# A change to a kernel

A Trainium2 kernel in Tile. Each change is traced through the code before it is run; then its result is given, and at the end why.

## The inputs

From the reference program:

~~~python
D_MODEL = 1024
BATCH = 1
SEQ = 1024
DEPTH = 2
N_MIXERS = 2
N_HGRN_LAYERS = (DEPTH + 1) // 2
N_MLA_LAYERS = DEPTH // 2
RMS_EPS = 1e-6
HGRN_EXPAND = 128
HGRN_HEADS = D_MODEL // HGRN_EXPAND
HGRN_VDIM = D_MODEL // HGRN_HEADS
HGRN_CHUNK = 64
MLA_HEADS = D_MODEL // 128
MLA_NOPE = 128
MLA_ROPE = 64
MLA_QK_HEAD = MLA_NOPE + MLA_ROPE
MLA_V_HEAD = 128
MLA_Q_LORA = D_MODEL // 4
MLA_KV_LORA = D_MODEL // 4
ROPE_THETA = 10000.0
Q_BLOCK = 128
D_FF = 2816
FFN_CONV = 3
kernel_name = "hybrid_hgrn2_mla_convffn_trunk"
_drawn_inputs = setup_inputs
def setup_inputs(seed: int = 0) -> dict:
    key = jax.random.key(seed)
    ks = iter(jax.random.split(key, 32))
    def nrm(shape, scale):
        return jax.random.normal(next(ks), shape, jnp.float32) * scale
    def gain(shape):
        return 1.0 + 0.02 * jax.random.normal(next(ks), shape, jnp.float32)
    D = D_MODEL
    x = jax.random.normal(next(ks), (BATCH, SEQ, D), jnp.float32)
    offsets = jax.random.randint(next(ks), (BATCH, 1), 0, 4096, dtype=jnp.int32)
    positions = offsets + jnp.arange(SEQ, dtype=jnp.int32)[None, :]
    return {
        "x": x,
        "positions": positions,
        "norm_mix": gain((DEPTH, D)),
        "norm_ffn": gain((DEPTH, D)),
        "hgrn_w_in": nrm((N_HGRN_LAYERS, D, 4 * D), D ** -0.5),
        "hgrn_lower_bounds": nrm((N_HGRN_LAYERS, HGRN_HEADS * HGRN_EXPAND), 0.1),
        "hgrn_out_norm": gain((N_HGRN_LAYERS, HGRN_VDIM)),
        "hgrn_w_out": nrm((N_HGRN_LAYERS, D, D), D ** -0.5),
        "mla_w_in": nrm((N_MLA_LAYERS, D, MLA_Q_LORA + MLA_KV_LORA + MLA_ROPE), D ** -0.5),
        "mla_q_a_norm": gain((N_MLA_LAYERS, MLA_Q_LORA)),
        "mla_w_q_up": nrm((N_MLA_LAYERS, MLA_Q_LORA, MLA_HEADS * MLA_QK_HEAD), MLA_Q_LORA ** -0.5),
        "mla_kv_a_norm": gain((N_MLA_LAYERS, MLA_KV_LORA)),
        "mla_w_kv_up": nrm((N_MLA_LAYERS, MLA_KV_LORA, MLA_HEADS * (MLA_NOPE + MLA_V_HEAD)), MLA_KV_LORA ** -0.5),
        "mla_q_norm": gain((N_MLA_LAYERS, MLA_QK_HEAD)),
        "mla_k_norm": gain((N_MLA_LAYERS, MLA_QK_HEAD)),
        "mla_w_out": nrm((N_MLA_LAYERS, MLA_HEADS * MLA_V_HEAD, D), (MLA_HEADS * MLA_V_HEAD) ** -0.5),
        "ffn_w_up": nrm((DEPTH, D, 2 * D_FF), D ** -0.5),
        "ffn_conv_w": nrm((DEPTH, FFN_CONV, 2 * D_FF), FFN_CONV ** -0.5),
        "ffn_conv_b": nrm((DEPTH, 2 * D_FF), 0.01),
        "ffn_w_down": nrm((DEPTH, D_FF, D), D_FF ** -0.5),
    }
def setup_inputs(seed=0):
    import zlib
    import numpy as np
    out = dict(_drawn_inputs(seed))
    spreads = {}
    factors = {'norm_mix': 2.998,
     'norm_ffn': 3.091,
     'hgrn_out_norm': 4.29,
     'mla_q_a_norm': 8.0,
     'mla_kv_a_norm': 8.0,
     'mla_q_norm': 8.0,
     'mla_k_norm': 8.0,
     'ffn_conv_b': 6.061}
    for name, (base, spread) in spreads.items():
        noise = np.random.default_rng([zlib.crc32(name.encode()), seed]).standard_normal(out[name].shape)
        drawn = base * np.exp(spread * noise) if base else spread * noise
        out[name] = __import__('jax').numpy.asarray(drawn.astype(out[name].dtype))
    for name, factor in factors.items():
        out[name] = (out[name] * factor).astype(out[name].dtype)
    return out
~~~

## The kernel

This version passes the check below. Parts that the changes do not touch are left out, as marked.

~~~python
from contextlib import ExitStack
import numpy as np
import concourse.bass as bass
import concourse.tile as tile
from concourse import mybir
from concourse.masks import make_identity
from concourse._compat import with_exitstack
F32 = mybir.dt.float32
F32R = mybir.dt.float32r
BF16 = mybir.dt.bfloat16
I32 = mybir.dt.int32
U8 = mybir.dt.uint8
AF = mybir.ActivationFunctionType
ALU = mybir.AluOpType
AX = mybir.AxisListType
PSUM = bass.MemoryType.PSUM
P = 128
D = 1024
S = 1024
HF = 512
KD = D // P
HEADS = 8
DFF = 2816
NFF = DFF // P
EPS = 1e-6
ROPE = 64
QK = 192
LEVELS = (1, 2, 4, 8, 16, 32)
PC = {}
# ... lines 30 to 34 left out
NPC = _n
NEG = -1e30
MAGIC = 12582912.0
RSQRT_SEED = float(np.float32(6.245059016440429e18))
def _parts(value, bits, n):
    out = []
    rest = np.longdouble(value)
    for _ in range(n):
        e = int(np.floor(np.log2(float(rest))))
        unit = np.longdouble(2.0) ** (e - bits + 1)
        p = np.floor(rest / unit) * unit
        out.append(float(p))
        rest = rest - p
    return out
@with_exitstack
def trunk_kernel(ctx: ExitStack, tc: tile.TileContext, x, pos, par, gout, cst, msk, w_hin, w_hout,
# ... lines 51 to 53 left out
    const = ctx.enter_context(tc.tile_pool(name="const", bufs=1))
    xpool = ctx.enter_context(tc.tile_pool(name="xpool", bufs=1))
    hpool = ctx.enter_context(tc.tile_pool(name="hpool", bufs=1))
    wpool = ctx.enter_context(tc.tile_pool(name="wpool", bufs=3))
    tpool = ctx.enter_context(tc.tile_pool(name="tpool", bufs=2))
    psg = ctx.enter_context(tc.tile_pool(name="psg", bufs=2, space=PSUM))
    def ps_mm():
        return psg.tile([P, HF], F32, tag="mm", name="ps_mm")
    def ps_misc(tag="misc"):
        return psg.tile([P, HF], F32, tag=tag, name="ps_misc", bufs=1 if tag == "misc" else 2)
    def ps_wo():
        return psg.tile([P, HF], F32, tag="wo", name="ps_wo")
    xflat = [xpool.tile([P, KD * HF], F32, tag=f"x{hf}", name=f"x{hf}") for hf in range(2)]
    xt = [t.rearrange("p (k n) -> p k n", k=KD) for t in xflat]
    xs = nc.dram_tensor("x_spill", (2, P, KD, HF), F32).ap()
    acts = nc.dram_tensor("act_spill", (NFF, P, S), F32).ap()
    def fetch_w(src):
        raw = wpool.tile([P, 1024], F32, tag="wraw", name="wraw", bufs=2)
        nc.sync.dma_start(out=raw, in_=src)
        return raw
    prm = const.tile([P, NPC], F32, name="prm")
    nc.sync.dma_start(out=prm, in_=par)
    first = []
    for k in range(0, KD, 2):
        nc.sync.dma_start(out=xt[0][:, k:k + 2, :], in_=x[0][:, k:k + 2, :])
        if k < 4:
            first.append(fetch_w(w_hin[8 - 4 * k]))
    ident = const.tile([P, P], F32, name="ident")
    make_identity(nc, ident)
    ones = const.tile([P, 2], F32, name="ones")
    pool.memset(ones, 1.0)
    ones_r = const.tile([P, P], F32R, name="ones_r")
    pool.memset(ones_r.bitcast(F32), 1.0)
    identb = const.tile([P, P], BF16, name="identb")
    make_identity(nc, identb)
    cmask = const.tile([P, P], BF16, name="cmask")
# ... lines 90 to 92 left out
    fold = const.tile([P, 2, 64], F32, name="fold")
# ... lines 94 to 97 left out
    cs = const.tile([P, 4], F32, name="cs")
    masks = const.tile([P, len(LEVELS), 64], U8, name="masks")
    rope_t = const.tile([P, 2, HF], F32, name="rope_t")
    def pcol(name, i):
        c = PC[name] + i
        return prm[:, c:c + 1]
    def split(src, hi, lo, lo_eng=pool, hi_eng=act):
        if hi_eng is act:
            act.copy(out=hi, in_=src)
        else:
            dve.tensor_copy(out=hi, in_=src)
        lo_eng.tensor_tensor(out=lo, in0=src, in1=hi.bitcast(F32), op=ALU.subtract)
    def load_w(src, tag="w", wp=None, bufs=3, eng=pool):
        lo_eng = dve if first else eng
        raw = first.pop(0) if first else fetch_w(src)
        hi = (wp or wpool).tile([P, 1024], F32R, tag=tag + "hi", name="whi", bufs=bufs)
        lo = (wp or wpool).tile([P, 1024], F32R, tag=tag + "lo", name="wlo", bufs=bufs)
        split(raw, hi, lo, lo_eng=lo_eng)
        return hi, lo
    def v3(ap, a):
        return ap.rearrange("p (a b) -> p a b", a=a)
    def acc3(ps, steps):
        n = len(steps)
        for i, (lh, ll, rh, rl) in enumerate(steps):
            pe.matmul(ps, lhsT=lh, rhs=rh, start=(i == 0), stop=False)
            pe.matmul(ps, lhsT=lh, rhs=rl, start=False, stop=False)
            pe.matmul(ps, lhsT=ll, rhs=rh, start=False, stop=(i == n - 1))
    def rsqrt(v, y, z):
        dve.tensor_scalar(out=y.bitcast(I32), in0=v.bitcast(I32), scalar1=1, scalar2=0x3fffffff,
                          op0=ALU.logical_shift_right, op1=ALU.bitwise_xor)
        dve.tensor_scalar(out=y, in0=y, scalar1=RSQRT_SEED, scalar2=None, op0=ALU.mult)
        for _ in range(3):
            dve.tensor_tensor(out=z, in0=y, in1=y, op=ALU.mult)
            dve.scalar_tensor_tensor(out=z, in0=z, scalar=-0.5, in1=v, op0=ALU.mult, op1=ALU.mult)
            dve.scalar_tensor_tensor(out=y, in0=z, scalar=1.5, in1=y, op0=ALU.add, op1=ALU.mult)
    def token_sums(groups, tag="misc"):
        ps = ps_misc(tag)
        n = 4 * len(groups)
        for gi, sqs in enumerate(groups):
            for t in range(4):
                c = 2 * (4 * gi + t)
                for i, sq in enumerate(sqs):
                    pe.matmul(ps[:, c:c + 2], lhsT=sq[:, t * P:(t + 1) * P], rhs=ones[0:sq.shape[0], 0:2],
                              start=(i == 0), stop=(i == len(sqs) - 1))
        return ps[:, 0:2 * n].rearrange("p (t two) -> p t two", two=2)[:, :, 0]
    def token_rstd(groups, n, extra=None, tag="misc", name="st_y", vname="st_v"):
        sums = token_sums(groups, tag)
        w = 4 * len(groups)
        v = tpool.tile([P, w], F32, tag=vname, name="st_v", bufs=2 if vname == "st_v" else 1)
        y = tpool.tile([P, w], F32, tag=name, name="st_y", bufs=2 if name == "st_y" else 1)
        z = tpool.tile([P, w], F32, tag="st_z", name="st_z")
        if extra is None:
            dve.tensor_scalar(out=v, in0=sums, scalar1=1.0 / n, scalar2=EPS, op0=ALU.mult, op1=ALU.add)
        else:
            dve.scalar_tensor_tensor(out=v, in0=sums, scalar=1.0 / n, in1=extra, op0=ALU.mult, op1=ALU.add)
        rsqrt(v, y, z)
        return (y, v) if vname != "st_v" else y
    def diag(y, lo_eng):
        yh = tpool.tile([P, 4], F32R, tag="yh", name="yh")
        yl = tpool.tile([P, 4], F32, tag="yl", name="yl")
        dve.tensor_copy(out=yh, in_=y)
        dve.tensor_tensor(out=yl, in0=y, in1=yh.bitcast(F32), op=ALU.subtract)
        dg = tpool.tile([P, 2, 4, P], F32R, tag="diag", name="dg", bufs=1)
        for i, (eng, src) in enumerate(((dve, yh.bitcast(F32)), (lo_eng, yl))):
            eng.tensor_tensor(out=dg[:, i], in0=ident[:, None, :].broadcast_to([P, 4, P]),
                              in1=src[:, :, None].broadcast_to([P, 4, P]), op=ALU.mult)
        return dg
    def bcast(y, tag="misc", lo_eng=pool):
        dg = diag(y, lo_eng)
        ps = ps_misc(tag)
        for i in range(2):
            pe.matmul(ps, lhsT=ones_r, rhs=dg[:, i].rearrange("p a b -> p (a b)"), start=(i == 0), stop=(i == 1))
        return ps
    def token_scale(hf):
        acc = tpool.tile([P, HF], F32, tag="acc", name="acc", bufs=1)
        acc2 = tpool.tile([P, 2 * HF], F32, tag="diag", name="acc2", bufs=1)[:, 0:HF]
        act.activation(out=acc2, in_=xt[hf][:, 0, :], func=AF.Square)
        for k in range(1, KD):
            if k == 4:
                act.activation(out=acc, in_=xt[hf][:, k, :], func=AF.Square)
                continue
            sq = tpool.tile([P, HF], F32, tag="sq", name="sq")
            act.activation(out=sq, in_=xt[hf][:, k, :], func=AF.Square)
            if k < 4:
                pool.tensor_tensor(out=acc2, in0=acc2, in1=sq, op=ALU.add)
            else:
                dve.tensor_tensor(out=acc, in0=acc, in1=sq, op=ALU.add)
        dve.tensor_tensor(out=acc, in0=acc, in1=acc2, op=ALU.add)
        return token_rstd([[acc]], D, name=f"y{hf}", vname=f"v{hf}")
    def spread_scale(hf, y, lo_eng=pool):
        rb = tpool.tile([P, HF], F32, tag=f"rb{hf}", name="rb", bufs=1)
        act.copy(out=rb, in_=bcast(y, lo_eng=lo_eng))
        return rb
    def norm_x(hf, which, layer, spread=True, lo_eng=pool):
        hh = hpool.tile([P, KD, HF], F32R, tag=f"hh{hf}", name="hh")
        hl = hpool.tile([P, KD, HF], F32R, tag=f"hl{hf}", name="hl")
        for k in range(KD):
            xk, gain = xt[hf][:, k, :], pcol(which, 8 * layer + k)
            act.activation(out=hh[:, k, :], in_=xk, func=AF.Identity, scale=gain)
            dve.scalar_tensor_tensor(out=hl[:, k, :], in0=xk, scalar=gain, in1=hh[:, k, :].bitcast(F32),
                                     op0=ALU.mult, op1=ALU.subtract)
        y, v = token_scale(hf)
        if not spread:
            return hh, hl, y, v
        return hh, hl, spread_scale(hf, y, lo_eng), y
    KH = KD // 2
    LO, HI = slice(0, KH), slice(KH, KD)
    def normalize(hf, layer):
        nc.sync.dma_start(out=xs[hf], in_=xt[hf])
        rb = spread_scale(hf, token_scale(hf)[0], dve)
        for k in (0, 4, 1, 5, 2, 6, 3, 7):
            xk = xt[hf][:, k, :]
            dve.scalar_tensor_tensor(out=xk, in0=xk, scalar=pcol("ffn", 8 * layer + k), in1=rb,
                                     op0=ALU.mult, op1=ALU.mult)
    def operand(src, wp, tag):
        t = wp.tile([P, 2, KH, HF], F32R, tag=tag, name="bop", bufs=1)
        split(src, t[:, 0], t[:, 1], lo_eng=dve)
        return t
    def first_half(layer):
        normalize(0, layer)
        return [operand(xt[0][:, LO, :], hpool, "hh0"), operand(xt[0][:, HI, :], hpool, "hl0")]
    def second_half(layer, ep):
        normalize(1, layer)
        b11, b12, b21, b22 = xt[0][:, LO, :], xt[1][:, LO, :], xt[0][:, HI, :], xt[1][:, HI, :]
        f2 = ep.tile([P, KH, HF], F32, tag="e2", name="f2")
        def diff(o, a, b):
            dve.tensor_tensor(out=o, in0=a, in1=b, op=ALU.subtract)
        diff(b11, b12, b11)
        diff(f2, b22, b11)
        t2 = operand(f2, hpool, "hh1")
        t1 = operand(b11, hpool, "hl1")
        diff(b12, b22, b12)
        t3 = operand(b12, ep, "e0")
        r22 = operand(b22, ep, "e1")
        diff(b21, b21, f2)
        t4 = operand(b21, ep, "e2")
        return t1, t2, t3, t4, r22
    def add_x(hf, d, ps):
        dve.tensor_tensor(out=xt[hf][:, d, :], in0=xt[hf][:, d, :], in1=ps, op=ALU.add)
    def hgrn(layer, h):
        with ExitStack() as st:
            tp = st.enter_context(tc.tile_pool(name="g_t", bufs=2))
            early = st.enter_context(tc.tile_pool(name="g_e", bufs=2))
            wv = st.enter_context(tc.tile_pool(name="g_wv", bufs=1))
            wop = st.enter_context(tc.tile_pool(name="g_wo", bufs=2))
            ps = st.enter_context(tc.tile_pool(name="g_ps", bufs=1, space=PSUM))
            lbv = pslice = prm[:, PC["lb"]:PC["lb"] + HEADS]
            sm = [wv.tile([P, HEADS], F32, tag=f"lb{i}", name=f"lb{i}") for i in range(5)]
# ... lines 246 to 253 left out
            def weights(hd):
                wf = load_w(w_hin[8 + hd])
                wq = load_w(w_hin[hd])
                vgh = wv.tile([P, KD, 2 * P], F32R, tag="vgh", name="vgh")
                vgl = wv.tile([P, KD, 2 * P], F32R, tag="vgl", name="vgl")
                for i, src in enumerate((w_hin[16 + hd], w_hin[24 + hd])):
                    raw = vg_first.pop(0) if vg_first else fetch_w(src)
                    split(v3(raw, KD), vgh[:, :, i * P:(i + 1) * P], vgl[:, :, i * P:(i + 1) * P],
                          lo_eng=dve if vg_first else pool)
                wts[hd] = wf, wq, vgh, vgl
            def project(hd, hf, bank=ps_mm):
                wf, wq, vgh, vgl = wts[hd]
                hh, hl, rb, y = h[hf]
                def proj(w):
                    p = bank()
                    acc3(p, [(w[0][:, k * P:(k + 1) * P], w[1][:, k * P:(k + 1) * P], hh[:, k, :], hl[:, k, :])
                             for k in range(KD)])
                    return p
                pf = proj(wf)
                Fg = early.tile([P, HF], F32, tag="F", name="Fg")
                K = tp.tile([P, HF], F32, tag="K", name="K")
                dve.tensor_tensor(out=Fg, in0=pf, in1=rb, op=ALU.mult)
                act.activation(out=K, in_=Fg, func=AF.Sigmoid, scale=-1.0)
                act.activation(out=Fg, in_=Fg, func=AF.Sigmoid)
                pool.tensor_scalar(out=Fg, in0=Fg, scalar1=oml[:, hd:hd + 1], scalar2=lb[:, hd:hd + 1],
                                   op0=ALU.mult, op1=ALU.add)
                pool.tensor_scalar(out=K, in0=K, scalar1=oml[:, hd:hd + 1], scalar2=0.0, op0=ALU.mult, op1=ALU.add)
                pq = proj(wq)
                q = early.tile([P, HF], F32, tag="q", name="q", bufs=1)
                Q = tp.tile([P, HF], F32, tag="Q", name="Q")
                dve.tensor_tensor(out=q, in0=pq, in1=rb, op=ALU.mult)
                act.activation(out=Q, in_=q, func=AF.Sigmoid)
                dve.tensor_tensor(out=q, in0=q, in1=Q, op=ALU.mult)
                dve.tensor_tensor(out=Q, in0=q, in1=Fg, op=ALU.mult)
                v = tp.tile([P, 4, P], F32, tag="v", name="v")
                g = tp.tile([P, 4, P], F32, tag="g", name="g", bufs=3)
                for tt in range(2):
                    pv = ps_mm()
                    for t2 in range(2):
                        t = 2 * tt + t2
                        ts_ = slice(t * P, (t + 1) * P)
                        acc3(pv[:, t2 * 256:(t2 + 1) * 256],
                             [(hh[:, k, ts_], hl[:, k, ts_], vgh[:, k, :], vgl[:, k, :]) for k in range(KD)])
                    p3 = v3(pv, 2)
                    for t2 in range(2):
                        t = 2 * tt + t2
                        yt = y[:, t:t + 1]
                        act.activation(out=v[:, t, :], in_=p3[:, t2, 0:P], func=AF.Identity, scale=yt)
                        act.activation(out=g[:, t, :], in_=p3[:, t2, P:2 * P], func=AF.Sigmoid, scale=yt)
                        dve.scalar_tensor_tensor(out=g[:, t, :], in0=p3[:, t2, P:2 * P], scalar=yt, in1=g[:, t, :],
                                                 op0=ALU.mult, op1=ALU.mult)
                pool.tensor_tensor(out=g, in0=g, in1=goutb[:, None, :].broadcast_to([P, 4, P]), op=ALU.mult)
                return Fg, K, q, Q, v, g
            def recur(hd, hf, prj, state):
                Fg, K, q, Q, v, g = prj
                def scores(qq):
                    sc = ps.tile([P, 4, 64], F32, tag="sc", name="sc", bufs=2)
                    for c in range(4):
                        for b in range(2):
                            sl = slice(c * P + b * 64, c * P + b * 64 + 64)
                            pe.matmul(sc[b * 64:b * 64 + 64, c, :], lhsT=K[:, sl], rhs=qq[:, sl], start=True, stop=True)
                    return sc
                SD = tp.tile([P, 4, 64], F32, tag="SD", name="SD", bufs=1)
                dve.tensor_tensor(out=SD, in0=scores(q), in1=fold[:, None, 0:64].broadcast_to([P, 4, 64]), op=ALU.mult)
                def scale(tot, m):
                    nb = HF // (2 * m)
                    tv = tot.rearrange("p (b two) -> p b two", two=2)
                    Qv = Q.rearrange("p (b two m) -> p b two m", two=2, m=m)
                    Kv = K.rearrange("p (b two m) -> p b two m", two=2, m=m)
                    dve.tensor_tensor(out=Qv[:, :, 1, :], in0=Qv[:, :, 1, :],
                                      in1=tv[:, :, 0:1].broadcast_to([P, nb, m]), op=ALU.mult)
                    pool.tensor_tensor(out=Kv[:, :, 0, :], in0=Kv[:, :, 0, :],
                                       in1=tv[:, :, 1:2].broadcast_to([P, nb, m]), op=ALU.mult)
                    nt = tp.tile([P, nb], F32, tag=f"tot{m}", name=f"tot{m}", bufs=2 if m == 64 else 1)
                    dve.tensor_tensor(out=nt, in0=tv[:, :, 0], in1=tv[:, :, 1], op=ALU.mult)
                    return nt
# ... lines 330 to 334 left out
                sc = ps.tile([P, 4, 64], F32, tag="sc", name="sc64", bufs=2)
# ... lines 336 to 338 left out
                ST = tp.tile([P, 4, P], F32, tag="ST", name="ST", bufs=1)
# ... lines 340 to 344 left out
                pT = ps.tile([P, 4, P], F32, tag="sc", name="pT", bufs=2)
# ... lines 346 to 349 left out
                po = ps.tile([P, 4, P], F32, tag="o", name="po")
                ss = tp.tile([P, 4], F32, tag="ss", name="ss")
                junk = tp.tile([P, P], F32, tag="junk", name="junk", bufs=1)
                for c in range(4):
# ... lines 354 to 357 left out
                    if not (hf == 1 and c == 3):
                        pu = ps.tile([P, P], F32, tag="sc", name="pu", bufs=2)
                        pe.matmul(pu, lhsT=kT[:, c, :], rhs=v[:, c, :], start=True, stop=True)
                        ns = tp.tile([P, P], F32, tag=f"state{hd % 2}", name="state")
# ... lines 362 to 369 left out
                y = tp.tile([P, 4], F32, tag="oy", name="oy")
                z = tp.tile([P, 4], F32, tag="oz", name="oz")
# ... lines 372 to 377 left out
            def flip(g):
                pT2 = ps_misc().rearrange("p (a b) -> p a b", a=4)
                for c in range(4):
                    pe.transpose(pT2[:, c, :], g[:, c, :], ident)
                oh = tp.tile([P, HF], F32R, tag="oh", name="oh")
                ol = tp.tile([P, HF], F32R, tag="ol", name="ol")
                split(pT2.rearrange("p a b -> p (a b)"), oh, ol, lo_eng=dve)
                return oh, ol
            def wout(hf, wo, oh, ol):
                for d in range(KD):
                    p = ps_wo()
                    acc3(p, [(wo[0][:, d * P:(d + 1) * P], wo[1][:, d * P:(d + 1) * P], oh, ol)])
                    add_x(hf, d, p)
# ... lines 391 to 393 left out
            for i, tag in enumerate(("hh1", "hl1")):
                raw = hpool.tile([P, 1024], F32, tag=tag, name="vgraw", padded_shape=[P, KD * HF])
# ... lines 396 to 399 left out
            goutb = wv.tile([P, P], F32, tag="goutb", name="goutb")
            nc.sync.dma_start(out=goutb, in_=gout.partition_broadcast(P))
            nc.sync.dma_start(out=cs, in_=cst)
            mstage = tp.tile([P, len(LEVELS), 64], F32, tag="ST", name="mstage", bufs=1)
# ... lines 404 to 408 left out
            for i, (hd, hf) in enumerate(units):
                if hf == 0:
                    wos[hd] = load_w(w_hout[hd], "wo", wop, 2)
                late = [(pend[0], pend[1], *flip(pend[2]))] if i else []
                g, states[hd] = recur(hd, hf, prj, states.get(hd))
                for w in late:
                    wout(*w)
                pend = (hf, wos[hd], g)
                if i + 1 < len(units):
                    if units[i + 1][0] != hd:
                        weights(units[i + 1][0])
                    prj = project(*units[i + 1])
                if i + 2 == len(units):
                    h2 = first_half(layer)
            wout(pend[0], pend[1], *flip(pend[2]))
            return h2
    def rope_table(tp):
# ... lines 426 to 428 left out
        for hf in range(2):
            pi = tp.tile([P, HF], I32, tag="u", name="pi", bufs=1)
            nc.sync.dma_start(out=pi, in_=pos[hf * HF:(hf + 1) * HF].partition_broadcast(P))
            a = tp.tile([P, HF], F32, tag="y0", name="ang", bufs=1)
            kf = tp.tile([P, HF], F32, tag="y1", name="kf", bufs=1)
# ... lines 434 to 445 left out
    def mla(h):
        with ExitStack() as st:
            tp = st.enter_context(tc.tile_pool(name="m_t", bufs=2))
            mp = st.enter_context(tc.tile_pool(name="m_c", bufs=1))
            pp_ = st.enter_context(tc.tile_pool(name="m_p", bufs=3))
            ps = st.enter_context(tc.tile_pool(name="m_ps", bufs=1, space=PSUM))
            krot = tp.tile([P, 2, HF], F32, tag="krot", name="krot", bufs=1)
            ckv = mp.tile([P, 2, 2, S], F32R, tag="ckv", name="ckv")
            krs = mp.tile([P, 2, 4], F32, tag="krs", name="krs")
            vc = mp.tile([P, 2, 4], F32, tag="vc", name="vc")
            rc = mp.tile([P, 2, 4], F32, tag="rc", name="rc")
            vq = mp.tile([P, 2, 4], F32, tag="vq", name="vq")
            def ps_s():
                return ps.tile([P, HF], F32, tag="s", name="sp", bufs=3)
            def cproj(w, hf, bank=ps_mm):
                p = bank()
                hh, hl = h[hf][:2]
                acc3(p, [(w[0][:, k * P:(k + 1) * P], w[1][:, k * P:(k + 1) * P], hh[:, k, :], hl[:, k, :])
                         for k in range(KD)])
                return p
            def clora(w, dst, gname, hf, v, bank=ps_mm):
# ... lines 467 to 471 left out
                for i, p in enumerate(ps_):
# ... lines 473 to 476 left out
                    sq = (tpool.tile([P, HF], F32, tag="sq", name="csq") if dst is not ckv and hf else
                          tpool.tile([P, HF], F32, tag=f"rb{i}", name="csq", bufs=1))
# ... lines 479 to 486 left out
            def ropek(w, hf):
                p = cproj(w, hf)
                y = h[hf][2]
                kr = tpool.tile([P, HF], F32, tag="acc", name="kr", bufs=1)
                dve.scalar_tensor_tensor(out=kr, in0=p, scalar=pcol("kt", 0), in1=rope_t[:, hf, :],
                                         op0=ALU.mult, op1=ALU.mult)
                sq = tpool.tile([P, HF], F32, tag="sq", name="krsq")
# ... lines 494 to 496 left out
                dve.scalar_tensor_tensor(out=k4, in0=token_sums([[sq[0:64, :]]], tag="wo"), scalar=1.0 / QK, in1=k4,
                                         op0=ALU.mult, op1=ALU.mult)
# ... lines 499 to 502 left out
            def rootc(hf):
                y, v4, r4 = h[hf][2], vc[:, hf, :], rc[:, hf, :]
                z = tpool.tile([P, 8], F32, tag="st_z", name="cz")[:, 0:4]
                rsqrt(v4, r4, z)
                dve.tensor_tensor(out=z, in0=v4, in1=r4, op=ALU.mult)
                dve.tensor_tensor(out=z, in0=z, in1=y, op=ALU.mult)
                dve.tensor_tensor(out=krot[:, hf, :], in0=krot[:, hf, :], in1=bcast(z, tag="wo"), op=ALU.mult)
            def cq_tile():
                return hpool.tile([P, 2, 2, S], F32R, tag="hl0", name="cq")
            wts = {}
            def weights(pr):
                wts["q", pr] = [v3(t, 2).rearrange("p k (h c) -> p k h c", h=2) for t in load_w(w_qup[pr])]
                wts["kv", pr] = [v3(t, 2).rearrange("p k (h c) -> p k h c", h=2) for t in load_w(w_kvup[pr])]
            def lora(w, c, hd, c0, hf):
                p = ps_mm()
                sl = slice(hf * HF, (hf + 1) * HF)
                acc3(p, [(w[0][:, k, hd % 2, c0:c0 + P], w[1][:, k, hd % 2, c0:c0 + P], c[:, 0, k, sl], c[:, 1, k, sl])
                         for k in range(2)])
                return p
            def kproj(hd):
                kgs, sqs = [], []
                for hf in range(2):
                    p = lora(wts["kv", hd // 2], ckv, hd, 0, hf)
                    sq = tpool.tile([P, HF], F32, tag="sq", name="ksq")
                    act.activation(out=sq, in_=p, func=AF.Square)
                    kg = tpool.tile([P, HF], F32, tag=f"rb{hf}", name="kg", bufs=1)
                    act.activation(out=kg, in_=p, func=AF.Identity, scale=pcol("kn", 0))
                    kgs.append(kg)
                    sqs.append([sq])
                return kgs, token_rstd(sqs, QK, krs.rearrange("p a b -> p (a b)"), tag="wo")
            def knorm(hd, kgs, y):
                kk = hpool.tile([P, 4, S], F32R, tag=f"hh{hd % 2}", name="kk")
                for hf in range(2):
                    sl = slice(hf * HF, (hf + 1) * HF)
                    rb = bcast(y[:, 4 * hf:4 * hf + 4], tag="wo")
                    kg = kgs[hf]
                    dve.tensor_tensor(out=kg, in0=kg, in1=rb, op=ALU.mult)
                    split(kg, kk[:, 0, sl], kk[:, 1, sl], lo_eng=dve)
                    kt = tpool.tile([P, HF], F32, tag="acc", name="kt", bufs=1)
                    dve.tensor_tensor(out=kt, in0=krot[:, hf, :], in1=rb, op=ALU.mult)
                    split(kt, kk[:, 2, sl], kk[:, 3, sl])
                return kk
            def qproj(hd, hf):
                qq = tp.tile([P, 3, HF], F32R, tag="q", name="qq")
                pn = lora(wts["q", hd // 2], cq, hd, 0, hf)
                pt = lora(wts["q", hd // 2], cq, hd, P, hf)
                sq = tpool.tile([P, HF], F32, tag="sq", name="qsq")
                act.activation(out=sq, in_=pn, func=AF.Square)
                sq2 = tpool.tile([P, HF], F32, tag="sq", name="qsq2")
                act.activation(out=sq2[0:64, :], in_=pt[0:64, :], func=AF.Square)
                pool.tensor_tensor(out=sq[0:64, :], in0=sq[0:64, :], in1=sq2[0:64, :], op=ALU.add)
                y = token_rstd([[sq]], QK, vq[:, hf, :], tag="wo")
                rq = tp.tile([P, 4], F32, tag="rq", name="rq")
                dve.tensor_scalar(out=rq, in0=y, scalar1=float(QK ** -0.5), scalar2=None, op0=ALU.mult)
                act.activation(out=qq[:, 0, :], in_=pn, func=AF.Identity, scale=pcol("qn", 0))
                dve.scalar_tensor_tensor(out=qq[:, 1, :], in0=pn, scalar=pcol("qn", 0),
                                         in1=qq[:, 0, :].bitcast(F32), op0=ALU.mult, op1=ALU.subtract)
                qt = tp.tile([P, 2, HF], F32, tag="qt", name="qt", bufs=1)
                for i in range(2):
                    rows = slice(64 * i, 64 * i + 64)
                    dve.scalar_tensor_tensor(out=qt[0:64, i, :], in0=pt[rows, :], scalar=pcol("qt", 0)[rows],
                                             in1=rope_t[rows, hf, :], op0=ALU.mult, op1=ALU.mult)
                rot = qt[0:64, 0, :]
                pool.tensor_tensor(out=rot, in0=rot, in1=qt[0:64, 1, :], op=ALU.add)
                act.copy(out=qq[0:64, 2, :], in_=rot)
                pool.tensor_tensor(out=qq[64:P, 2, :], in0=rot, in1=qq[0:64, 2, :].bitcast(F32), op=ALU.subtract)
                return qq, rq
            def vproj(pr):
                vv = hpool.tile([P, 8, 2, 256], F32R, tag="hl1", name="vv")
# ... lines 572 to 586 left out
            def attend(hd, b, kk, vv, qq, rq, oh, ol):
                pts = []
                for j in (2 * b, 2 * b + 1):
# ... lines 590 to 593 left out
                    mx = tp.tile([P, 2], F32, tag="mx", name="mx")
# ... lines 595 to 607 left out
                    nb = tp.tile([P, 1], F32, tag="nb", name="nb")
# ... lines 609 to 612 left out
                    pp = pp_.tile([P, S], F32, tag="p", name="pp")
                    sm = tp.tile([P, 2], F32, tag="sm", name="sm")
# ... lines 615 to 624 left out
                for i in range(b + 1):
# ... lines 626 to 631 left out
                    th = tp.tile([P, 4 * P], F32R, tag="pth", name="th")
                    tl = tp.tile([P, 4 * P], F32R, tag="ptl", name="tl")
# ... lines 634 to 646 left out
                split(po, oh[:, sl], ol[:, sl], lo_eng=dve)
            def wout(hf, wo, o):
                for d in range(KD):
                    p = ps_mm()
                    acc3(p, [(wo[0][:, d * P:(d + 1) * P], wo[1][:, d * P:(d + 1) * P], o[0], o[1])])
                    add_x(hf, d, p)
            def otile():
                return (tp.tile([P, HF], F32R, tag="oh", name="oh"), tp.tile([P, HF], F32R, tag="ol", name="ol"))
# ... lines 655 to 658 left out
            wq.append([pp_.tile([P, S], F32R, tag="p", name="wcq") for _ in range(2)])
# ... lines 660 to 677 left out
            for hd in range(HEADS):
                more = hd + 1 < HEADS
                if more and hd % 2 == 1:
                    weights((hd + 1) // 2)
                o0 = otile()
                attend(hd, 0, kk, vv, *q0, *o0)
                if late:
                    wout(*late)
                wo = load_w(w_mout[hd], "wo", tp, 1)
                if more:
                    kp = kproj(hd + 1)
                attend(hd, 1, kk, vv, *q0, *o0)
                if more:
                    q0 = qproj(hd + 1, 0)
                o1 = otile()
                attend(hd, 2, kk, vv, *q1, *o1)
                wout(0, wo, o0)
                if more:
                    kk2 = knorm(hd + 1, *kp)
                attend(hd, 3, kk, vv, *q1, *o1)
                if not more:
                    h2 = first_half(1)
                late = (1, wo, o1)
                if more:
                    kk = kk2
                    q1 = qproj(hd + 1, 1)
                    if hd % 2 == 1:
                        vv = vproj((hd + 1) // 2)
            wout(*late)
            return h2
    def ffn(layer, h):
        with ExitStack() as st:
            wfp = st.enter_context(tc.tile_pool(name="f_w", bufs=1))
            fps = st.enter_context(tc.tile_pool(name="f_ps", bufs=3, space=PSUM))
            def ps_up():
                return fps.tile([P, HF], F32, tag="up", name="ps_up")
            up_phase(layer, h, wfp, ps_up)
            return down_phase(layer, wfp, ps_up)
    def up_phase(layer, h, wfp, ps_up):
        with ExitStack() as st:
            ep = st.enter_context(tc.tile_pool(name="f_e", bufs=1))
            b11, b21 = h
            us, ys = [[t[:, i * S:(i + 1) * S] for i in range(4)] for t in xflat]
            def combos(j):
                g = fetch_w(w_up[layer][j])
                u = fetch_w(w_up[layer][NFF + j])
                a11, a12, a21, a22 = g[:, 0:HF], g[:, HF:S], u[:, 0:HF], u[:, HF:S]
                def pair(tag="wc", wp=wfp, bufs=3):
                    return [wp.tile([P, S], F32R, tag=tag + x, name="w" + x, bufs=bufs) for x in ("hi", "lo")]
                t1 = pair("w", wpool, 3)
                split(g, *t1, lo_eng=dve)
                t4 = [x[:, 0:HF] for x in pair("w", wpool, 3)]
                split(a22, *t4, lo_eng=dve)
                for o, p, q, op in ((a22, a21, a22, ALU.add), (a21, a11, a21, ALU.subtract),
                                    (a11, a22, a11, ALU.subtract), (a12, a12, a11, ALU.subtract)):
                    dve.tensor_tensor(out=o, in0=p, in1=q, op=op)
                t2 = pair()
                split(g, *t2, lo_eng=dve)
                t3 = pair()
                split(u, *t3, lo_eng=dve)
                def half(t, i):
                    return [x[:, i * HF:(i + 1) * HF] for x in t]
                return dict(a11=half(t1, 0), a12=half(t1, 1), s2=half(t2, 0), s4=half(t2, 1), s3=half(t3, 0),
                            s1=half(t3, 1), a22=t4)
            def product(p, a, b, first=True):
                for k in range(KH):
                    ks = slice(k * P, (k + 1) * P)
                    for n, (l, r) in enumerate(((0, 0), (0, 1), (1, 0))):
                        pe.matmul(p, lhsT=a[l][:, ks], rhs=b[:, r, k, :], start=first and k == 0 and n == 0,
                                  stop=k == KH - 1 and n == 2, skip_group_check=not first)
            def cw(i, ff):
                return pcol("cw", (layer * 3 + i) * 44 + ff)
            def conv(ff, u, y):
                act.activation(out=y, in_=u, func=AF.Identity, scale=cw(2, ff),
                               bias=pcol("cb", layer * 44 + ff))
                for i in (1, 2):
                    dve.scalar_tensor_tensor(out=y[:, i:S], in0=u[:, 0:S - i], scalar=cw(2 - i, ff), in1=y[:, i:S],
                                             op0=ALU.mult, op1=ALU.add)
            def add(dst, p):
                dve.tensor_tensor(out=dst, in0=dst, in1=p, op=ALU.add)
            L, R = slice(0, HF), slice(HF, S)
            ts = {}
            def start(j):
                c = combos(j)
                ug, uu = us[2 * (j % 2)], us[2 * (j % 2) + 1]
                c.update(ug=ug, uu=uu, yb=ps_mm(), wb=ps_wo())
                product(c["yb"], c["a11"], b11)
                product(c["wb"], c["a12"], b21)
                return c
            def opened(c):
                act.copy(out=c["ug"][:, L], in_=c["yb"])
                add(c["ug"][:, L], c["wb"])
            def tail(j, c):
                product(c["zb"], c["a22"], t4, False)
                add(c["uu"][:, L], c["zb"])
                y = ys[2 * (j % 2) + 1]
                conv(NFF + j, c["uu"], y)
                yg = c["yg"]
                dve.tensor_tensor(out=yg, in0=yg, in1=y, op=ALU.mult)
                nc.sync.dma_start(out=acts[j], in_=yg)
            def middle(j, c, prev):
                product(c["yb"], c["s2"], t2, False)
                act.copy(out=c["uu"][:, L], in_=c["yb"])
                if prev is not None:
                    tail(j - 1, prev)
                product(c["yb"], c["s1"], t1, False)
                act.copy(out=c["uu"][:, R], in_=c["yb"])
                c["zb"] = ps_up()
                product(c["zb"], c["s3"], t3)
                add(c["uu"][:, R], c["zb"])
                product(c["yb"], c["s4"], r22, False)
                act.copy(out=c["ug"][:, R], in_=c["yb"])
                yg = ys[2 * (j % 2)]
                conv(j, c["ug"], yg)
                act.activation(out=yg, in_=yg, func=AF.Silu)
                c["yg"] = yg
            c0, c1 = start(0), start(1)
            t1, t2, t3, t4, r22 = second_half(layer, ep)
            opened(c0)
            opened(c1)
            middle(0, c0, None)
            middle(1, c1, c0)
            prev = c1
            for j in range(2, NFF):
                c = start(j)
                opened(c)
                middle(j, c, prev)
                prev = c
            tail(NFF - 1, prev)
    def down_phase(layer, wfp, ps_up):
        with ExitStack() as st:
            tp = st.enter_context(tc.tile_pool(name="f_t", bufs=1))
            ring = None
            h2 = []
            for hf in range(2):
                nc.sync.dma_start(out=xt[hf], in_=xs[hf])
            for hf in range(2):
                ring = hpool.tile([P, 2, KH, HF], F32R, tag=f"hl{hf}", name="ring")
                acc = [ps_mm(), ps_mm(), ps_wo(), ps_wo(), ps_up(), ps_up(), ps_up()]
                if hf == 1 and layer == 0:
                    h2.append(norm_x(0, "mix", 1, spread=False))
                acc.append(ps_misc())
                late = 3 if hf == 1 and layer == 0 else 0
                held = []
                def mm(j, d, w, a):
                    for n, (l, r) in enumerate(((0, 0), (0, 1), (1, 0))):
                        pe.matmul(acc[d], lhsT=w[l][:, d * P:(d + 1) * P], rhs=a[:, r], start=j == 0 and n == 0,
                                  stop=j == NFF - 1 and n == 2)
                for j in range(NFF):
                    w = load_w(w_down[layer][j], eng=dve)
                    raw = tpool.tile([P, HF], F32, tag=f"rb{j % 2}", name="araw", bufs=1)
                    nc.sync.dma_start(out=raw, in_=acts[j][:, hf * HF:(hf + 1) * HF])
                    a = ring[:, :, j % KH, :]
                    split(raw, a[:, 0], a[:, 1], lo_eng=dve)
                    held.append((j, KD - 1, w, a))
                    for d in range(KD - 1):
                        mm(j, d, w, a)
                    if j >= late:
                        while held:
                            mm(*held.pop(0))
                    if layer == 0 and hf == 0 and j == 1:
                        rope_table(tp)
                for d in range(KD):
                    add_x(hf, d, acc[d])
                    if layer == 1 and d % 2 == 1:
                        nc.sync.dma_start(out=out[hf][:, d - 1:d + 1, :], in_=xt[hf][:, d - 1:d + 1, :])
            if layer == 0:
                h2.append(lambda: norm_x(1, "mix", 1, spread=False))
            return h2
# ... lines 847 to 851 left out
def host_arrays(inp):
# ... lines 853 to 857 left out
    def cols(a):
        return np.asarray(a).reshape(-1, P).T
    qn = np.asarray(inp["mla_q_norm"])[0]
    kn = np.asarray(inp["mla_k_norm"])[0]
    def tail(g):
        a, b = g[P:P + 32], g[P + 32:P + 64]
        return np.concatenate([a, b, b, a])[:, None]
# ... lines 865 to 872 left out
    cst[:, 0] = np.tile(inv, 4)
# ... lines 874 to 880 left out
    def ktiles(w):
        w = np.asarray(w)
        k, n = w.shape
        return np.ascontiguousarray(w.reshape(k // P, P, n // P, P).transpose(2, 1, 0, 3)).reshape(n // P, P, k)
# ... lines 885 to 888 left out
    arr["w_min"] = ktiles(np.concatenate([wi[:, :512], r1, r2, r2, r1], axis=1))
    def up2(w, parts):
        w = np.asarray(w)[0].reshape(2, P, 4, 2, -1)
        w = np.concatenate([w[..., a:b] for a, b in parts], axis=-1)
        return np.ascontiguousarray(w.transpose(2, 1, 0, 3, 4)).reshape(4, P, 1024)
# ... lines 894 to 897 left out
    arr["w_up"] = np.stack([ktiles(wu[l]) for l in range(2)])
    arr["w_down"] = np.ascontiguousarray(np.asarray(inp["ffn_w_down"]).reshape(2, NFF, P, D))
    return arr
def kernel(**inputs):
# ... lines 902 to 905 left out
    for name, a in host_arrays(inputs).items():
        arrays[f"in_{name}_dram"] = a
        args[name] = nc.dram_tensor(f"in_{name}_dram", a.shape, mybir.dt.from_np(a.dtype), kind="ExternalInput").ap()
    args["out"] = nc.dram_tensor("out_0_dram", (2, P, KD, HF), F32, kind="ExternalOutput").ap()
# ... lines 910 to 915 left out
~~~

## The check

Each version is built for the chip and then run in the instruction-level simulator with its race detector on. The run must end, and the outputs must be finite and agree with the reference within bounds. A version can fail by a data race, a semaphore race, a deadlock, NaN or inf, wrong values, a read of memory that it has not written, or a refusal by the build. The simulator fills memory that was never written with NaN and refuses most reads of bytes that still belong to an earlier tile. Tile gives a tile its slot at its first write; tiles of one tag take their slots in the order in which the code first writes them, while other ready work may be reordered; a deadlock over slots is found when the kernel is built.

## Change 1, to the kernel above

~~~diff
--- before.py
+++ after.py
@@ -67,6 +67,7 @@
     xt = [t.rearrange("p (k n) -> p k n", k=KD) for t in xflat]
     xs = nc.dram_tensor("x_spill", (2, P, KD, HF), F32).ap()
     acts = nc.dram_tensor("act_spill", (NFF, P, S), F32).ap()
+    opening = nc.dram_tensor("open_spill", (NFF, P, S), F32).ap()
     def fetch_w(src):
         raw = wpool.tile([P, 1024], F32, tag="wraw", name="wraw", bufs=2)
         nc.sync.dma_start(out=raw, in_=src)
@@ -202,6 +203,27 @@
         return hh, hl, spread_scale(hf, y, lo_eng), y
     KH = KD // 2
     LO, HI = slice(0, KH), slice(KH, KD)
+    OPENED = tuple(range(1, 17, 2))
+    L, R = slice(0, HF), slice(HF, S)
+    def halves(t):
+        return [[x[:, i * HF:(i + 1) * HF] for x in t] for i in range(2)]
+    def product(p, a, b, first=True):
+        for k in range(KH):
+            ks = slice(k * P, (k + 1) * P)
+            for n, (l, r) in enumerate(((0, 0), (0, 1), (1, 0))):
+                pe.matmul(p, lhsT=a[l][:, ks], rhs=b[:, r, k, :], start=first and k == 0 and n == 0,
+                          stop=k == KH - 1 and n == 2, skip_group_check=not first)
+    def open_strips(layer, h, parts):
+        b11, b21 = h
+        for j in OPENED:
+            a11, a12 = halves(load_w(w_up[layer][j], eng=dve))
+            p = ps_mm()
+            t = parts[:, j // 2 % 4, :]
+            product(p, a11, b11)
+            act.copy(out=t[:, R], in_=p)
+            product(p, a12, b21, False)
+            act.copy(out=t[:, L], in_=p)
+            nc.sync.dma_start(out=opening[j], in_=t)
     def normalize(hf, layer):
         nc.sync.dma_start(out=xs[hf], in_=xt[hf])
         rb = spread_scale(hf, token_scale(hf)[0], dve)
@@ -224,11 +246,11 @@
             dve.tensor_tensor(out=o, in0=a, in1=b, op=ALU.subtract)
         diff(b11, b12, b11)
         diff(f2, b22, b11)
-        t2 = operand(f2, hpool, "hh1")
-        t1 = operand(b11, hpool, "hl1")
+        t2 = operand(f2, ep, "e0")
+        t1 = operand(b11, ep, "e1")
         diff(b12, b22, b12)
-        t3 = operand(b12, ep, "e0")
-        r22 = operand(b22, ep, "e1")
+        t3 = operand(b12, hpool, "hl1")
+        r22 = operand(b22, hpool, "hh1")
         diff(b21, b21, f2)
         t4 = operand(b21, ep, "e2")
         return t1, t2, t3, t4, r22
@@ -418,7 +440,7 @@
                     if units[i + 1][0] != hd:
                         weights(units[i + 1][0])
                     prj = project(*units[i + 1])
-                if i + 2 == len(units):
+                if i + 1 == len(units):
                     h2 = first_half(layer)
             wout(pend[0], pend[1], *flip(pend[2]))
             return h2
@@ -690,8 +712,11 @@
                 if more:
                     q0 = qproj(hd + 1, 0)
                 o1 = otile()
+                if not more:
+                    wout(0, wo, o0)
                 attend(hd, 2, kk, vv, *q1, *o1)
-                wout(0, wo, o0)
+                if more:
+                    wout(0, wo, o0)
                 if more:
                     kk2 = knorm(hd + 1, *kp)
                 attend(hd, 3, kk, vv, *q1, *o1)
@@ -718,14 +743,17 @@
             ep = st.enter_context(tc.tile_pool(name="f_e", bufs=1))
             b11, b21 = h
             us, ys = [[t[:, i * S:(i + 1) * S] for i in range(4)] for t in xflat]
-            def combos(j):
+            def combos(j, opened):
                 g = fetch_w(w_up[layer][j])
                 u = fetch_w(w_up[layer][NFF + j])
                 a11, a12, a21, a22 = g[:, 0:HF], g[:, HF:S], u[:, 0:HF], u[:, HF:S]
                 def pair(tag="wc", wp=wfp, bufs=3):
                     return [wp.tile([P, S], F32R, tag=tag + x, name="w" + x, bufs=bufs) for x in ("hi", "lo")]
-                t1 = pair("w", wpool, 3)
-                split(g, *t1, lo_eng=dve)
+                c = {}
+                if not opened:
+                    t1 = pair("w", wpool, 3)
+                    split(g, *t1, lo_eng=dve)
+                    c["a11"], c["a12"] = halves(t1)
                 t4 = [x[:, 0:HF] for x in pair("w", wpool, 3)]
                 split(a22, *t4, lo_eng=dve)
                 for o, p, q, op in ((a22, a21, a22, ALU.add), (a21, a11, a21, ALU.subtract),
@@ -735,16 +763,9 @@
                 split(g, *t2, lo_eng=dve)
                 t3 = pair()
                 split(u, *t3, lo_eng=dve)
-                def half(t, i):
-                    return [x[:, i * HF:(i + 1) * HF] for x in t]
-                return dict(a11=half(t1, 0), a12=half(t1, 1), s2=half(t2, 0), s4=half(t2, 1), s3=half(t3, 0),
-                            s1=half(t3, 1), a22=t4)
-            def product(p, a, b, first=True):
-                for k in range(KH):
-                    ks = slice(k * P, (k + 1) * P)
-                    for n, (l, r) in enumerate(((0, 0), (0, 1), (1, 0))):
-                        pe.matmul(p, lhsT=a[l][:, ks], rhs=b[:, r, k, :], start=first and k == 0 and n == 0,
-                                  stop=k == KH - 1 and n == 2, skip_group_check=not first)
+                (c["s2"], c["s4"]), (c["s3"], c["s1"]) = halves(t2), halves(t3)
+                c["a22"] = t4
+                return c
             def cw(i, ff):
                 return pcol("cw", (layer * 3 + i) * 44 + ff)
             def conv(ff, u, y):
@@ -755,19 +776,44 @@
                                              op0=ALU.mult, op1=ALU.add)
             def add(dst, p):
                 dve.tensor_tensor(out=dst, in0=dst, in1=p, op=ALU.add)
-            L, R = slice(0, HF), slice(HF, S)
-            ts = {}
-            def start(j):
-                c = combos(j)
+            def strip(j, prev):
+                opened = j in OPENED
+                c = combos(j, opened)
+                c["j"] = j
                 ug, uu = us[2 * (j % 2)], us[2 * (j % 2) + 1]
-                c.update(ug=ug, uu=uu, yb=ps_mm(), wb=ps_wo())
-                product(c["yb"], c["a11"], b11)
-                product(c["wb"], c["a12"], b21)
+                c["uu"] = uu
+                yb = ps_mm()
+                if opened:
+                    nc.sync.dma_start(out=ug, in_=opening[j])
+                else:
+                    product(yb, c["a11"], b11)
+                    act.copy(out=ug[:, L], in_=yb)
+                    wb = ps_wo()
+                    product(wb, c["a12"], b21)
+                    add(ug[:, L], wb)
+                def read(dst):
+                    if opened:
+                        dve.tensor_tensor(out=dst, in0=ug[:, R], in1=yb, op=ALU.add)
+                    else:
+                        act.copy(out=dst, in_=yb)
+                product(yb, c["s2"], t2, opened)
+                read(uu[:, L])
+                if prev is not None:
+                    tail(prev)
+                product(yb, c["s1"], t1, False)
+                read(uu[:, R])
+                c["zb"] = ps_up()
+                product(c["zb"], c["s3"], t3)
+                add(uu[:, R], c["zb"])
+                product(yb, c["s4"], r22, False)
+                read(ug[:, R])
+                yg = ys[2 * (j % 2)]
+                conv(j, ug, yg)
+                act.activation(out=yg, in_=yg, func=AF.Silu)
+                c["yg"] = yg
                 return c
-            def opened(c):
-                act.copy(out=c["ug"][:, L], in_=c["yb"])
-                add(c["ug"][:, L], c["wb"])
-            def tail(j, c):
+            def tail(c):
+                j = c["j"]
                 product(c["zb"], c["a22"], t4, False)
                 add(c["uu"][:, L], c["zb"])
                 y = ys[2 * (j % 2) + 1]
@@ -775,35 +821,13 @@
                 yg = c["yg"]
                 dve.tensor_tensor(out=yg, in0=yg, in1=y, op=ALU.mult)
                 nc.sync.dma_start(out=acts[j], in_=yg)
-            def middle(j, c, prev):
-                product(c["yb"], c["s2"], t2, False)
-                act.copy(out=c["uu"][:, L], in_=c["yb"])
-                if prev is not None:
-                    tail(j - 1, prev)
-                product(c["yb"], c["s1"], t1, False)
-                act.copy(out=c["uu"][:, R], in_=c["yb"])
-                c["zb"] = ps_up()
-                product(c["zb"], c["s3"], t3)
-                add(c["uu"][:, R], c["zb"])
-                product(c["yb"], c["s4"], r22, False)
-                act.copy(out=c["ug"][:, R], in_=c["yb"])
-                yg = ys[2 * (j % 2)]
-                conv(j, c["ug"], yg)
-                act.activation(out=yg, in_=yg, func=AF.Silu)
-                c["yg"] = yg
-            c0, c1 = start(0), start(1)
+            parts = hpool.tile([P, 4, S], F32, tag="hh1", name="parts")
             t1, t2, t3, t4, r22 = second_half(layer, ep)
-            opened(c0)
-            opened(c1)
-            middle(0, c0, None)
-            middle(1, c1, c0)
-            prev = c1
-            for j in range(2, NFF):
-                c = start(j)
-                opened(c)
-                middle(j, c, prev)
-                prev = c
-            tail(NFF - 1, prev)
+            open_strips(layer, h, parts)
+            prev = None
+            for j in range(NFF):
+                prev = strip(j, prev)
+            tail(prev)
     def down_phase(layer, wfp, ps_up):
         with ExitStack() as st:
             tp = st.enter_context(tc.tile_pool(name="f_t", bufs=1))
~~~

### Trace

1. The diff, hunk by hunk.
- Hunk 1: a new DRAM tensor `opening`, (22, 128, 1024) fp32.
- Hunk 2: `OPENED` = 1, 3, ..., 15; `L`, `R`, `halves` and `product` move up. The new `open_strips` uses tags "whi"/"wlo", "wraw", PSUM tag "mm", slices of `parts` and `opening[j]`.
- Hunk 3: in `second_half`, t2 moves to ep "e0", t1 to ep "e1", t3 to hpool "hl1", r22 to hpool "hh1".
- Hunk 4: in `hgrn`, `first_half` runs at `i + 1 == len(units)` instead of `i + 2`.
- Hunk 5: in `mla`, the last head's `wout(0, wo, o0)` moves before `attend(hd, 2, ...)`.
- Hunk 6: `combos` skips the t1 split for opened strips.
- Hunk 7: `start`, `opened` and `middle` merge into `strip`; PSUM tags "mm", "wo", "up".
- Hunk 8: a new tile `parts` in hpool tag "hh1"; the order is `parts`, `second_half`, `open_strips`, strip loop.

2. Slots of tag "hh1". `hpool` is made with `bufs=1`. `parts = hpool.tile([P, 4, S], F32, tag="hh1", name="parts")` passes no other count, and `operand` passes `bufs=1`. The tag has one slot. `parts` is 4 × 1024 × 4 = 16384 bytes per partition. An operand tile is 2 × 4 × 512 × 4 = 16384 bytes, so the slot does not grow. After the change two tiles of this tag live in `up_phase`: `parts` and r22.

3. Which of the two takes the slot first? The `tile()` call for `parts` stands first, but a slot is given at the first write.
- `second_half(layer, ep)` runs next. Inside it `r22 = operand(b22, hpool, "hh1")` calls `split(src, t[:, 0], t[:, 1], lo_eng=dve)`, whose `act.copy(out=hi, in_=src)` is the first write of r22.
- The first write of `parts` is `act.copy(out=t[:, R], in_=p)` in `open_strips`, with j = 1 and `t = parts[:, 0, :]`. The call `open_strips(layer, h, parts)` stands after `second_half`.
- Tiles of one tag are first written in code order, so r22 holds the slot and `parts` must wait for its release.

4. When is r22 released? A tile is released after all its accessors. r22 is read by `product(yb, c["s4"], r22, False)` in every strip, j = 0 to 21. The slot is free only after the 12 matmuls of strip 21.

5. Does a reader of r22 depend on `parts`? Run strip 1, with `opened` true.
- `nc.sync.dma_start(out=ug, in_=opening[j])` reads `opening[1]`.
- `opening[1]` is written only by `nc.sync.dma_start(out=opening[j], in_=t)`, which reads `parts[:, 0, :]` after the two `act.copy` writes.
- `product(yb, c["s2"], t2, opened)` starts bank `yb`. Then `read(uu[:, L])` is `dve.tensor_tensor(out=dst, in0=ug[:, R], in1=yb, op=ALU.add)`, which needs the load of `ug`.
- `product(yb, c["s1"], t1, False)` writes `yb` again and must follow that read. `read(uu[:, R])` follows, and then `product(yb, c["s4"], r22, False)`.

So strip 1's read of r22 needs the read of `yb`, which needs `opening[1]`, which needs the write of `parts`. That write needs the "hh1" slot, which needs the release of r22, which needs strip 1's read of r22. The chain returns to its start.

6. Can reordering break the ring? Every link is a data dependency or a slot wait, not a queue position. Strip 0 does not touch `opening`, yet its `yb = ps_mm()` is also caught. Tag "mm" has 2 slots (`psg` has `bufs=2`). In `open_strips`, j = 1 and j = 3 take both, and each is released only after `act.copy(out=t[:, L], in_=p)` into `parts`. The j = 5 tile and strip 0's `yb` come later in the tag's order and never get a bank. No reader of r22 can run at all. The ring forms in layer 0, at the first `up_phase`, and slot deadlocks are found at build.

7. SBUF and PSUM space. ep still holds "e0", "e1", "e2" at 16384 bytes each. "hh1" and "hl1" keep their size. `open_strips` reuses `load_w`'s default tags in `wpool` with bufs 3, the same count as `pair("w", wpool, 3)`. PSUM has mm 2, wo 2, misc 1 and up 3, eight banks, with no tag added. Nothing grows.

8. Tag "e2". `f2` is written by `diff(f2, b22, b11)` and read by `operand(f2, ep, "e0")` and `diff(b21, b21, f2)`. Both stand before `t4 = operand(b21, ep, "e2")`, and t2 sits in another tag, so the hand-over completes. Tag "hl1": t3 waits for the earlier mixer tile, whose readers are all in `hgrn` or `mla`.

9. Hunk 4. At the last trip `first_half` writes "hh0" and "hl0" and normalizes `xt[0]` in place. The `wout(*w)` of `late` stands earlier in the same trip, so the pending half-0 add is traced before `normalize(0, ...)`. The final `wout(pend[0], ...)` is for the last unit. The list `units` is in lines left out, so its order is not settled here.

10. Hunk 5. For hd = 7, `o0` is written by `attend(hd, 0, ...)` and `attend(hd, 1, ...)`, and `wo` is loaded between them; the moved `wout(0, wo, o0)` follows both. `otile()` for `o1` uses the second slot of "oh"/"ol". The body of `attend` is partly left out.

11. Values, were the ring absent.
- In `open_strips`, `t[:, R]` = a11·b11 and, after accumulation, `t[:, L]` = a11·b11 + a12·b21. The old code built the same sum for `ug[:, L]`.
- For an opened strip `yb` starts fresh with s2·t2, since `first=opened` is true. Each `read` adds `ug[:, R]` = a11·b11.
- The last read, `read(ug[:, R])`, overwrites that term in place after its two earlier uses.
- For j = 0, 2, ... and 16 to 21, `first` is false and `yb` accumulates on a11·b11 as before.
- Slices `j // 2 % 4` run 0, 1, 2, 3, 0, 1, 2, 3 for j = 1 to 15, all inside 4.
- `read` has one PSUM input on VectorE. The Trainium skill, "PSUM — Partial Sum Buffer", allows at most one tensor input from PSUM per VectorE instruction, and that holds.

12. The views `us` alias `xflat[0]`. Strip 0 writes `ug[:, L]` after `second_half` has traced its reads of `xt[0]`. `b11` and `b21` in `up_phase` are the copies in "hh0" and "hl0", untouched by the `diff` calls. In `strip`, `tail(prev)` reads `prev["uu"]`, of the other parity, and its "up" tile is one of 3 slots.

13. Weighing. Steps 7, 8, 10, 11 and 12 close; step 9 rests partly on omitted lines and could at most affect values at run time. Steps 3 to 6 give a cycle over the single "hh1" slot that holds on every schedule and is met at build, before any value is computed. The forecast is a deadlock reported by the build.

Verdict before the run: it deadlocks (chance of passing: 4 in 100).

### Result

The version deadlocked.

~~~text
DeadlockException: Deadlock detected!
Tile whi_7011 (needed by I-7013, InstTensorCopy from kernel.py::107) is waiting for a slot of tag 'whi' (without tag= or offset=, a tile's tag is its name) of pool 'wpool' (bufs=3); all of that tag's slots are held by whi_6909, whi_6943, whi_6977.
Tile wraw_7077 (needed by I-7078, InstDMACopy from kernel.py::73) is waiting for a slot of tag 'wraw' (without tag= or offset=, a tile's tag is its name) of pool 'wpool' (bufs=2); all of that tag's slots are held by wraw_7009, wraw_7043.
Tile ps_mm_6981 (needed by I-6982, InstMatmult from kernel.py::214) is waiting for a slot of tag 'mm' of pool 'psg' (bufs=2); all of that tag's slots are held by ps_mm_6913, ps_mm_6947.
Tile parts_6822 (needed by I-6926, InstTensorCopy from kernel.py::223) is waiting for a slot of tag 'hh1' of pool 'hpool' (bufs=1); all of that tag's slots are held by bop_6900.
If the tiles on a line above must be live at the same time, raise bufs= for their tag or give some of them another tag.
  line 934, in kernel: with tile.TileContext(nc, schedule_with_timeline_sim=True) as tc:
~~~

## Trying a fix

Steps 2 to 6 found it: `parts_6822` waits for the single `hh1` slot held by `bop_6900`, which is r22; the `mm`, `whi` and `wraw` waits follow. The repair must finish `parts` before r22; calling `open_strips` first needs no further slot.

~~~diff
--- before.py
+++ after.py
@@ -823,6 +823,6 @@
                 nc.sync.dma_start(out=acts[j], in_=yg)
             parts = hpool.tile([P, 4, S], F32, tag="hh1", name="parts")
+            open_strips(layer, h, parts)
             t1, t2, t3, t4, r22 = second_half(layer, ep)
-            open_strips(layer, h, parts)
             prev = None
             for j in range(NFF):
~~~

`parts` now takes `hh1` first. `open_strips` reads only weights and the copies in `hh0` and `hl0`, so nothing it needs waits on `second_half`; r22 gets the slot after the last store to `opening`. No count or space total grows. The remaining risk lies in faults that the deadlock hid: the moved `first_half` with the left-out `units`, and the values of opened strips, which step 11 supports. A pass is likely. Chance of passing: 86 in 100.

The patched version passed the check.

The run confirms the swap and the changed version as a whole in the simulator; it was not run on a chip, and no run tests the moved `first_half` alone. The patch cures the fault. It gives up r22's early split, which now waits for the last store from `parts`. "must finish `parts` before r22" is too strong: staging each half strip through another tag, such as "rb0" of `tpool`, would also break the ring.

## Why change 1 failed

The check states the deciding rule: a tile gets its slot at its first write, and tiles of one tag are first written in code order. A tile whose data the readers of the slot's holder need, through whatever spill, must therefore come before that holder or use another slot. Before the change r22 had ep's "e1" to itself, and t2, the operand in "hh1", was the only tile of that tag in `up_phase`.

On a chip. The build stops while the instructions are being ordered, so no program exists and nothing reaches a chip.

The trace in hindsight. Steps 3 and 5 decided it: r22 is written before `parts` in the one-slot tag, and a reader of r22 needs `opening[1]`. The message confirms step 6: both "mm" slots are held while a third tile waits. Step 1 counts the diff's nine hunks as eight: its hunk 6 covers two of them, its hunk 7 the last two, and its hunk 8 lies in the ninth.

Step 9 rested on the left-out `units` list, and step 10 on the partly left-out `attend`. Step 9 is wrong that the last trip's `late` holds a half-0 add: the kernel above passes with `first_half` one trip earlier, before the add of the last unit but one, and a half-0 add after `normalize(0, ...)` would land on normalized data, so that unit is of half 1. The patched version keeps both hunks unchanged and passed, so neither shows a fault in this check, nor do step 11's sums; no run tested them one by one. The trace named no second fault.

To carry over. When a change adds a tile to a tag or moves one there, find the order in which the tag's tiles are first written, not declared. Where a later tile must wait for an earlier one's slot, check that no use of the earlier tile depends, even through a DRAM spill, on the later tile's data.
